# A change to a kernel

A Trainium2 kernel in Tile for eight cores. Each change is traced through the code before it is run; then its result is given, and at the end why.

## The inputs

From the reference program:

~~~python
D_MODEL = 1024
BATCH = 1
SEQ = 512
DEPTH = 1
DA_HEADS = 8
DA_DK = 64
DA_DV = 2 * DA_DK
Q_BLOCK = 128
ML_HEADS = 4
ML_DK = 128
ML_DV = 256
ML_CHUNK = 128
CONV_K = 4
PEER_HEADS = 8
PEER_TOPK = 16
N_KEYS = 128
N_EXPERTS = N_KEYS * N_KEYS
PEER_DKEY = 128
PEER_CHUNK = 128
DA_QK_W = DA_HEADS * 2 * DA_DK
DA_V_W = DA_HEADS * DA_DV
ML_QK_W = ML_HEADS * ML_DK
ML_V_W = ML_HEADS * ML_DV
IN_SIZES = (DA_QK_W, DA_QK_W, DA_V_W, ML_QK_W, ML_QK_W, ML_V_W, ML_V_W,
            ML_HEADS, ML_HEADS, D_MODEL, D_MODEL)
IN_W = sum(IN_SIZES)
ALPHA = (2 * DEPTH) ** 0.25
BETA = (8 * DEPTH) ** -0.25
LN_EPS = 1e-5
kernel_name = "hybrid_diffattn_mlstm_peer_deepnorm_adaln"
~~~

The reference program's inputs, by name, type and shape, before any split over the cores:

~~~text
x: bfloat16 [1, 512, 1024]
c: bfloat16 [1, 1024]
w_ada: bfloat16 [1, 1024, 6144]
b_ada: bfloat16 [1, 6144]
w_in: bfloat16 [1, 1024, 8200]
b_if: bfloat16 [1, 2, 4]
conv_w: bfloat16 [1, 4, 1024]
conv_b: bfloat16 [1, 1024]
da_lambda: bfloat16 [1, 4, 64]
da_subln_g: bfloat16 [1, 128]
ml_norm_g: bfloat16 [1, 1024]
w_br_attn: bfloat16 [1, 1024, 1024]
w_br_mlstm: bfloat16 [1, 1024, 1024]
w_out: bfloat16 [1, 1024, 1024]
ln1_g: bfloat16 [1, 1024]
ln1_b: bfloat16 [1, 1024]
peer_wq: bfloat16 [1, 1024, 1024]
peer_keys: bfloat16 [1, 2, 128, 64]
peer_u: bfloat16 [1, 16384, 1024]
peer_v: bfloat16 [1, 16384, 1024]
ln2_g: bfloat16 [1, 1024]
ln2_b: bfloat16 [1, 1024]
~~~

## The kernel

This version passes the check below. Parts that the changes do not touch are left out, as marked.

~~~python
import math
import numpy as np
import ml_dtypes
import concourse.bass as bass
from concourse import mybir
F32 = mybir.dt.float32
BF = mybir.dt.bfloat16
U32 = mybir.dt.uint32
A = mybir.ActivationFunctionType
O = mybir.AluOpType
X = mybir.AxisListType.X
DBG = None
WARM = 10
WARM2 = 9
U0 = 0
T = 512
D = 1024
G8 = [list(range(8))]
AX = ("core_a", "core_b", "hbm")
ALPHA = 2.0 ** 0.25
EPS = 1e-5
NEG = -1.0e30
OFF = dict(daq=0, dak=1024, dav=2048, mlq=3072, mlk=3584, mlv=4096, mlo=5120,
           mli=6144, mlf=6148, ga=6152, gm=7176)
def input_shard_spec():
    return {
        "peer_u": (None, AX, None),
        "peer_v": (None, AX, None),
    }
def _consts():
    i = np.arange(128)
    eye = np.eye(128, dtype=np.float32)
    mask_n = np.where(i[None, :] <= i[:, None], 0.0, NEG)
    mask_t = np.where(i[:, None] <= i[None, :], 0.0, NEG)
    j16 = np.broadcast_to(np.arange(16)[:, None], (16, 128)).reshape(1, 2048)
    cb = np.concatenate([eye, mask_n, mask_t], 1).astype(ml_dtypes.bfloat16)
    triu = (i[:, None] <= i[None, :]).astype(np.float32)
    pair = 0.5 * ((i[:, None] % 64) == (i[None, :] % 64)).astype(np.float32)
    quad = 0.25 * ((i[:, None] % 32) == (i[None, :] % 32)).astype(np.float32)
    cf = np.concatenate([eye, triu, pair, quad], 1).astype(np.float32)
    code = [j1 * 16 + j2 for j1, n in CAND for j2 in range(n)]
    ci = np.broadcast_to(np.concatenate([i, np.array(code)])[None, :], (128, 178)).astype(np.uint32)
    return cb, cf, np.ascontiguousarray(ci)
CAND = [(0, 16), (1, 8), (2, 5), (3, 4), (4, 3), (5, 2), (6, 2), (7, 2)] + [(j, 1) for j in range(8, 16)]
def kernel(tc, ins, outs):
    nc = tc.nc
    V, S, P, PE = nc.vector, nc.scalar, nc.gpsimd, nc.tensor
    out = outs[0]
    def dump(name, ap):
        if DBG is None:
            return
        t = nc.dram_tensor("dbg_" + name, list(ap.shape), ap.dtype)
        nc.sync.dma_start(t[tuple(slice(None) for _ in ap.shape)], ap)
        DBG["dbg_" + name] = 1
    cbn, cfn, cin = _consts()
# ... lines 56 to 61 left out
    ORD = mybir.DependencyInfo(mybir.DependencyClass.NoSync, mybir.DependencyReason.SCHED_ONLY)
    mm_i = [0]
    SYNC = mybir.DependencyInfo(mybir.DependencyClass.Sync, mybir.DependencyReason.DATA)
    bulk = []
    def load(dst, src, lag=4):
        d = nc.sync.dma_start(out=dst, in_=src)
        if len(bulk) >= lag:
            tc.add_manual_dep(d.ins, bulk[-lag].ins.name, SYNC, reason="bound the queue")
        bulk.append(d)
    def small(dst, src):
        return nc.sync.dma_start(out=dst, in_=src)
    def evac(dst, src):
        mm_i[0] += 1
        if mm_i[0] % 2:
            S.copy(dst, src)
        else:
            V.tensor_copy(dst, src)
    cur = {}
    def open_cc(dsts):
        cur["ctx"] = tc.collective(replica_groups=G8, shared_outs=dsts, sems=len(dsts))
        cur["cc"] = cur["ctx"].__enter__()
        cur["sems"] = list(cur["cc"].sems)
    def close_cc():
        cur["ctx"].__exit__(None, None, None)
    def gather(dst, src, pat="R p f -> S p R f"):
        cc, recv = cur["cc"], cur["sems"].pop(0)
        inc = cc.remote_dma_broadcast_einops(dst, src, remote_sem=recv, repeat=pat)
        cc.wait_inc(recv, inc, acquire=[dst])
    def a2a(dst, src, pat="R P S F -> S P R F"):
        cc, recv = cur["cc"], cur["sems"].pop(0)
        inc = cc.remote_dma_broadcast_einops(dst, src, remote_sem=recv, rearrange=pat)
        cc.wait_inc(recv, inc, acquire=[dst])
    with (
# ... lines 95 to 99 left out
        tc.tile_pool(name="drm", bufs=1, space=bass.MemoryType.DRAM) as drm,
    ):
        def mm_t(bf=False):
            return psm.tile([128, 1024], BF, name="mm") if bf else psm.tile([128, 512], F32, name="mm")
        def tr_t():
            return pst.tile([128, 1024], BF, name="tr")
        def sm_t():
            return pss.tile([128, 512], F32, name="sm")
        cb = kp.tile([128, 384], BF, name="cb")
        cf = kp.tile([128, 512], F32, name="cf")
        cint = kp.tile([128, 178], U32, name="cint")
        cvec = kp.tile([128, 8], BF, name="cvec")
        onesb = kp.tile([1, 512], BF, name="onesb")
        negb = kp.tile([1, 128], BF, name="negb")
        onesf = kp.tile([128, 128], F32, name="onesf")
        mhalf = kp.tile([128, 8], F32, name="mhalf")
# ... lines 116 to 119 left out
        ones2 = kp.tile([2, 1], BF, name="ones2")
# ... lines 121 to 123 left out
        eps2 = kp.tile([1, 2], F32, name="eps2")
# ... lines 125 to 130 left out
        xres = kp.tile([128, 2, 256], BF, name="xres")
        lnr = kp.tile([128, 2, 256], BF, name="lnr")
        lnq = kp.tile([128, 2, 256], BF, name="lnq")
        kn = kp.tile([128, 2, 64], BF, name="kn")
        uT = kp.tile([128, 4, 8, 512], BF, name="uT")
        def u_load(g, lag=2):
            d = nc.sync.dma_start_transpose(out=uT[:, g], in_=ins["peer_u"][0, g * 512:(g + 1) * 512, :])
            tc.add_manual_dep(d.ins, bulk[-lag].ins.name, SYNC, reason="bound the queue")
            bulk.append(d)
        def warm(n):
            wps = mm_t()
            for _ in range(n):
                PE.matmul(wps[:, 0:384], lhsT=ident, rhs=cb[:, 0:384], start=True, stop=True)
        def rsqrt(dst, src):
            P.tensor_tensor(dst, src, mhalf[0:src.shape[0], 0:src.shape[1]], op=O.pow)
        with tc.sbuf_pool(name="ph1", bufs=1) as p1, tc.sbuf_pool(name="ph1b", bufs=2) as p1b:
            wada_src = ins["w_ada"][0].rearrange("(p k) n -> p k n", p=128)
            xs = p1.tile([128, 4, D], BF, name="xs")
            def load_x(tb):
                nc.sync.dma_start(out=xs[:, tb], in_=ins["x"][0, tb * 128:(tb + 1) * 128, :])
# ... lines 151 to 154 left out
            wada1 = p1.tile([128, 8, 256], BF, name="wada1")
            nc.sync.dma_start(out=wada1[:], in_=wada_src[:, :, bass.ds(pid * 256, 256)])
            bada = p1.tile([6, 128], BF, name="bada")
# ... lines 158 to 160 left out
            wn_ = p1.tile([128, 2, D], BF, name="wn")
            wnb = p1.tile([128, 8, 2], BF, name="wnb")
            wn = wn_[:].rearrange("p a d -> p (a d)").rearrange("p (k c) -> p k c", k=8)
            wt = {}
            def load_w(nm, idx):
                wt[nm] = p1.tile([128, 8, 128], BF, name="w_" + nm)
                load(wt[nm][:], win[:, :, bass.ds(idx * 128 + OFF[nm], 128)], 3)
            with nc.allow_non_contiguous_dma(reason="gate columns"):
                load(wnb[:, :, 0:1], win[:, :, bass.ds(head + OFF["mli"], 1)], 2)
                load(wnb[:, :, 1:2], win[:, :, bass.ds(head + OFF["mlf"], 1)], 2)
            load_w("mlq", head)
            load_w("mlk", head)
            small(cf[:], cf_d[:, :])
            cwr = p1.tile([4, 256], BF, name="cwr")
            small(cwr[:, 0:128], ins["conv_w"][0, :, bass.ds(head * 128, 128)])
            small(cwr[:, 128:256], ins["conv_w"][0, :, bass.ds(head * 128 + 512, 128)])
            cbr = p1.tile([1, 256], BF, name="cbr")
            small(cbr[:, 0:128], ins["conv_b"][:, bass.ds(head * 128, 128)])
            small(cbr[:, 128:256], ins["conv_b"][:, bass.ds(head * 128 + 512, 128)])
            bif = p1.tile([128, 2], BF, name="bif")
# ... lines 181 to 186 left out
            lamt = p1.tile([128, 256], BF, name="lamt")
            small(lamt[:], ins["da_lambda"][0].rearrange("a b -> (a b)").partition_broadcast(128))
            grow = p1.tile([2, 128], BF, name="grow")
            small(grow[0:1, :], ins["ml_norm_g"][:, bass.ds(pid * 128, 128)])
            small(grow[1:2, :], ins["da_subln_g"][:, :])
            load_w("mlo", pid)
            cf32 = p1.tile([128, 8], F32, name="cf32")
            th = p1.tile([128, 8], F32, name="cth")
# ... lines 195 to 198 left out
            shl = p1.tile([128, 8, 2], BF, name="shl")
            V.tensor_copy(shl[:, :, 0], th[:])
            V.tensor_sub(shl[:, :, 1], th[:], shl[:, :, 0])
            mods = {nm: kp.tile([128, 8, nj], F32, name=nm) for nm, nj in [("mod1", 2), ("mod2", 4)]}
            yaall = kp.tile([128, 8, 64], BF, name="yaall")
            ymall = kp.tile([128, 8, 128], BF, name="ymall")
            gall = kp.tile([128, 8, 2, 64], BF, name="gall")
            gall_f = gall[:].rearrange("p r a t -> p r (a t)")
            open_cc([mods["mod1"][:]])
            def ada(w, nj, j0, nm, t=None):
                modp = (t or sm_t)()
                for j in range(nj):
                    for k in range(8):
                        PE.matmul(modp[:, 2 * j:2 * j + 2], lhsT=w[:, k, j * 128:(j + 1) * 128], rhs=shl[:, k, :],
                                  start=(k == 0), stop=(k == 7))
                PE.matmul(modp[:, 16:16 + nj], lhsT=bada[:], rhs=ident[0:6, j0:j0 + nj], start=True, stop=True)
                modc = p1.tile([128, nj], F32, name=nm + "c")
                mv = modp[:, 0:2 * nj].rearrange("p (j h) -> p j h", h=2)
                V.reduce_sum(modc[:], mv, axis=X)
                V.tensor_add(modc[:], modc[:], modp[:, 16:16 + nj])
                modall = mods[nm]
                gather(modall[:], modc[:])
                return modall[:].rearrange("p r j -> p (r j)")
            s_sched = tc.manual_schedule(engines={mybir.EngineType.PE, mybir.EngineType.Pool, mybir.EngineType.DVE})
            s_sched.__enter__()
            xh = xs
            sq3 = p1b.tile([128, D], BF, name="p0")
            ag4 = p1.tile([128, 4, 2], F32, name="ag4")
            rs4 = p1.tile([128, 4], F32, name="rs4")
            def x_stats(tb):
                if tb % 2 == 1:
                    acc3 = p1.tile([128, 2], F32, name=f"acc{tb}")
                    S.activation(sq3[:], xs[:, tb], A.Identity, accum_out=acc3[:, 0:1])
                    S.activation(sq3[:], xs[:, tb], A.Square, accum_out=acc3[:, 1:2])
                    V.tensor_scalar(ag4[:, tb], acc3[:], 1.0 / D, None, op0=O.mult)
                    V.scalar_tensor_tensor(ag4[:, tb, 1:2], ag4[:, tb, 0:1], ag4[:, tb, 0:1], ag4[:, tb, 1:2], op0=O.mult, op1=O.subtract, reverse1=True)
                else:
                    st = p1b.tile([128, 2, 6], F32, name="st")
# ... lines 237 to 241 left out
            def x_norm(tb):
                V.tensor_scalar(xh[:, tb], xs[:, tb], ag4[:, tb, 0:1], rs4[:, tb:tb + 1], op0=O.subtract, op1=O.mult)
            hT = p1.tile([128, 8, T], BF, name="hT")
# ... lines 245 to 248 left out
            def x_turn(tb):
                for k in range(8):
                    PE.transpose(tps[k // 2][:, (k % 2) * 512 + tb * 128:(k % 2) * 512 + (tb + 1) * 128],
                                 xh[:, tb, k * 128:(k + 1) * 128], ident)
# ... lines 253 to 266 left out
            sc1p = kp.tile([128, 8], F32, name="sc1p")
            V.tensor_scalar_add(sc1p[:], mod1[:, 8:16], 1.0)
            for k in range(8):
# ... lines 270 to 272 left out
                else:
                    hT_last = V.tensor_scalar(hT[:, k, :], src, sc1p[:, k:k + 1], mod1[:, k:k + 1], op0=O.mult, op1=O.add)
            s_sched.__exit__(None, None, None)
            def after_h(i):
                tc.add_manual_dep(i.ins, hT_last.ins.name, ORD, reason="vector order")
            wada2 = p1.tile([128, 8, 512], BF, name="xs")
            for hh in range(2):
                load(wada2[:, hh * 4:(hh + 1) * 4], wada_src[:, hh * 4:(hh + 1) * 4, bass.ds(pid * 512 + 2048, 512)])
            wg = p1.tile([128, 8, 256], BF, name="wg")
# ... lines 282 to 294 left out
            def load_d(nm, every=0):
                wD[nm] = w16p.tile([128, 8, D], BF, name="w16")
                src = ins[nm][0].rearrange("(k p) n -> p k n", p=128)
                for hh in range(8):
                    load(wD[nm][:, hh:hh + 1], src[:, hh:hh + 1])
                    if every and nm != "peer_wq" and len(smalls) > 8:
                        small(*smalls.pop(0))
            load_d("w_br_attn")
            load_d("w_br_mlstm", 1)
            load_d("w_out", 1)
            def zT(nm):
                ps = mm_t()
                for k in range(8):
                    PE.matmul(ps[:], lhsT=wt[nm][:, k, :], rhs=hT[:, k, :], start=(k == 0), stop=(k == 7))
                return ps
            z_sched = tc.manual_schedule(engines={mybir.EngineType.PE, mybir.EngineType.Pool})
            z_sched.__enter__()
            gif = p1.tile([128, 4, 2], F32, name="gif")
            gps = sm_t()
# ... lines 314 to 319 left out
            biff = p1.tile([128, 2], F32, name="biff")
# ... lines 321 to 323 left out
            ab = p1.tile([128, 4], F32, name="ab")
            V.scalar_tensor_tensor(ab[:], gf, -1.0, gf, op0=O.mult, op1=O.max)
            S.activation(ab[:], ab[:], A.Exp, scale=-1.0)
            S.activation(ab[:], ab[:], A.Ln, bias=1.0)
            lf = p1.tile([128, 4], F32, name="lf")
            V.scalar_tensor_tensor(lf[:], gf, 0.0, ab[:], op0=O.min, op1=O.subtract)
            ex = p1.tile([128, 4], F32, name="ex")
            V.memset(ex[:, 0:1], 0.0)
            V.tensor_tensor_scan(ex[:, 1:4], onesf[:, 0:3], lf[:, 0:3], 0.0, op0=O.mult, op1=O.add)
            qkT, pre_ = {}, {}
            for nm in ["mlq", "mlk"]:
                ps = mlq_ps if nm == "mlq" else zT(nm)
                pre = pre_[nm] = p1.tile([128, 515], BF, name="pre_" + nm)
                V.memset(pre[:, 0:3], 0.0)
                S.copy(pre[:, 3:515], ps[:])
            cw_ps = mm_t()
            for i in range(2):
                PE.matmul(cw_ps[:, i * 5:i * 5 + 4], lhsT=cwr[:, i * 128:(i + 1) * 128], rhs=ident[0:4, 0:4], start=True, stop=True)
                PE.matmul(cw_ps[:, i * 5 + 4:i * 5 + 5], lhsT=cbr[:, i * 128:(i + 1) * 128], rhs=ident[0:1, 0:1], start=True, stop=True)
            cwc = p1.tile([128, 10], F32, name="cwc")
            V.tensor_copy(cwc[:], cw_ps[:, 0:10])
            def conv(nm, ci):
                pre = pre_[nm]
                cv = p1.tile([128, 512], F32, name="cv") if ci else p1.tile([128, 512], F32, name="E0")
                c = lambda j: cwc[:, ci * 5 + j:ci * 5 + j + 1]
                if ci == 0:
                    V.tensor_scalar(cv[:], pre[:, 0:512], c(0), c(4), op0=O.mult, op1=O.add)
                    for j in range(1, 4):
                        V.scalar_tensor_tensor(cv[:], pre[:, j:j + 512], c(j), cv[:], op0=O.mult, op1=O.add)
                else:
                    P.tensor_scalar(cv[:], pre[:, 0:512], c(0), c(4), op0=O.mult, op1=O.add)
                    for j in range(1, 4):
                        cj = p1.tile([128, 512], F32, name="cj")
                        P.tensor_scalar_mul(cj[:], pre[:, j:j + 512], c(j))
                        P.tensor_tensor(cv[:], cv[:], cj[:], op=O.add)
                return cv
            def silu(nm, cv):
                tq = p1.tile([128, 512], F32, name="cj") if nm == "mlk" else p1b.tile([128, 512], F32, name="p1")
                S.activation(tq[:], cv[:], A.Tanh, scale=0.5)
                qkT[nm] = p1.tile([128, 512], BF, name="T_" + nm)
                V.scalar_tensor_tensor(qkT[nm][:], tq[:], 1.0, cv[:], op0=O.add, op1=O.mult)
            cvk = conv("mlk", 1)
            cvq = conv("mlq", 0)
            qT = p1.tile([128, 512], BF, name="qT")
            kT = p1.tile([128, 512], BF, name="kT")
            ps = zT("daq")
            S.mul(qT[:], ps[:], 0.125)
            ps = zT("dak")
            S.copy(kT[:], ps[:])
            cum = sm_t()
            PE.matmul(cum[:, 0:4], lhsT=triu, rhs=lf[:], start=True, stop=False)
            PE.matmul(cum[:, 0:4], lhsT=onesf[:], rhs=ex[:], start=False, stop=True)
            cc_ = p1.tile([128, 4], F32, name="cc_")
            V.tensor_sub(cc_[:], gi, cum[:, 0:4])
            bsb = p1.tile([128, 4], F32, name="bsb")
            V.tensor_sub(bsb[:], gi, cc_[:])
            yaT = p1.tile([128, 8, 64], BF, name="yaT")
            ymT = p1.tile([128, 8, 128], BF, name="ymT")
            P.memset(ymT[:, :, 64:128], 0.0)
            ssq = p1.tile([128, 8], F32, name="ssq")
            s0s = p1.tile([128, 4], F32, name="s0s")
            def scores(qb):
                n = 128 * (qb + 1)
                pr, sm1 = [], None
                for m in range(2):
                    sc = mm_t()
                    PE.matmul(sc[:, 0:n], lhsT=qT[m * 64:(m + 1) * 64, qb * 128:(qb + 1) * 128], rhs=kT[m * 64:(m + 1) * 64, 0:n], start=True, stop=False)
                    PE.matmul(sc[:, n - 128:n], lhsT=ident, rhs=maskN, start=False, stop=True)
                    mx = p1b.tile([128, 1], F32, name=f"mx{m}")
                    V.tensor_reduce(mx[:], sc[:, 0:n], axis=X, op=O.max, negate=True)
                    p = p1b.tile([128, 512], F32, name=f"p{m}")
                    if m == 0:
                        acc = s0s[:, qb:qb + 1]
                    else:
                        sm1 = p1b.tile([128, 1], F32, name="sm1")
                        acc = sm1[:]
                    S.activation(p[:, 0:n], sc[:, 0:n], A.Exp, bias=mx[:], accum_out=acc)
                    pr.append(p)
                return pr, sm1
            a_ins = {}
            def attend_a(qb, pr, sm1):
                n = 128 * (qb + 1)
                V.reciprocal(sm1[:], sm1[:])
                V.tensor_scalar(sm1[:], sm1[:], s0s[:, qb:qb + 1], nlam[:], op0=O.mult, op1=O.mult)
                a = p1b.tile([128, 512], BF, name="a")
                a_ins[qb] = V.scalar_tensor_tensor(a[:, 0:n], pr[1][:, 0:n], sm1[:], pr[0][:, 0:n], op0=O.mult, op1=O.add)
                return a
            def attend_t(qb, a):
                n = 128 * (qb + 1)
                tp = tr_t()
                for kb in range(qb + 1):
                    PE.transpose(tp[:, kb * 128:(kb + 1) * 128], a[:, kb * 128:(kb + 1) * 128], ident)
                aT = p1.tile([128, n], BF, name=f"aT{qb}")
                (S.copy if qb == 3 else V.tensor_copy)(aT[:, 0:n], tp[:, 0:n])
                return aT
            def attend_v(qb, aT):
                for kb in range(qb + 1):
                    PE.matmul(oda[:, qb * 128:(qb + 1) * 128], lhsT=aT[:, kb * 128:(kb + 1) * 128], rhs=vda[:, kb, :], start=(kb == 0), stop=(kb == qb))
            def attend_sq(qb):
                junk = p1b.tile([128, 128], BF, name="junk")
                S.activation(junk[:, 0:128], oda[:, qb * 128:(qb + 1) * 128], A.Square, accum_out=ssq[:, qb:qb + 1])
            vml = p1.tile([128, 4, 129], BF, name="vml")
            vda = p1.tile([128, 4, 128], BF, name="vda")
            V.memset(vml[:, :, 128:129], 1.0)
            def values(tb):
                ps = mm_t()
                for k in range(8):
                    PE.matmul(ps[:, 0:256], lhsT=hT[:, k, tb * 128:(tb + 1) * 128], rhs=wn[:, k, :], start=(k == 0), stop=(k == 7))
                ev = S.copy if tb < 2 else V.tensor_copy
                ev(vda[:, tb, :], ps[:, 128:256])
                ev(vml[:, tb, 0:128], ps[:, 0:128])
            chl = p1.tile([128, 2, 4], BF, name="chl")
            V.tensor_copy(chl[:, 0], cc_[:])
            chi = V.tensor_sub(chl[:, 1], cc_[:], chl[:, 0])
            crow = sm_t()
            for tb in range(4):
                for hl in range(2):
                    PE.matmul(crow[0:1, tb * 128:(tb + 1) * 128], lhsT=chl[:, hl, tb:tb + 1], rhs=ident, start=(hl == 0), stop=(hl == 1))
            lp = p1.tile([128, 2], F32, name="lp")
            ljunk = p1.tile([128, 2, 64], F32, name="ljunk")
            lam4 = lamt[:].rearrange("p (a m d) -> p a m d", a=2, m=2)
            lj = V.tensor_mul(ljunk[:], lam4[:, :, 0, :], lam4[:, :, 1, :])
            tc.add_manual_dep(lj.ins, chi.ins.name, ORD, reason="vector order")
            V.reduce_sum(lp[:], ljunk[:], axis=X)
            nlam = p1.tile([128, 1], F32, name="nlam")
            lpe = p1.tile([128, 2], F32, name="lpe")
            S.activation(lpe[:], lp[:], A.Exp)
            V.scalar_tensor_tensor(nlam[:], lpe[:, 1:2], -0.2, lpe[:, 0:1], op0=O.add, op1=O.subtract)
            st_, aa, aT = {}, {}, {}
            def score(qb):
                st_[qb] = scores(qb)
            def att(qb):
                aa[qb] = attend_a(qb, *st_[qb])
            def tra(qb):
                aT[qb] = attend_t(qb, aa[qb])
            score(3)
            Mr = p1.tile([1, 512], F32, name="Mr")
            V.tensor_tensor_scan(Mr[:], onesf[0:1, 0:1].to_broadcast([1, 512]), crow[0:1, :], 0.0, op0=O.mult, op1=O.max)
            Mhl = p1.tile([1, 2, 512], BF, name="Mhl")
            V.tensor_copy(Mhl[:, 0, :], Mr[:])
            V.tensor_sub(Mhl[:, 1, :], Mr[:], Mhl[:, 0, :])
            score(2)
            values(0)
            silu("mlq", cvq)
            att(3)
            values(1)
            ps = zT("mlo")
            to = p1.tile([128, 512], BF, name="to")
            sgo = p1.tile([128, 512], BF, name="sgo")
            S.activation(to[:], ps[:], A.Tanh, scale=0.5)
            tra(3)
            score(1)
            att(2)
            score(0)
            att(1)
            att(0)
            gates = p1.tile([128, 8, 2, 64], BF, name="gates")
            def gate_z(i):
                ps = mm_t()
                for k in range(8):
                    PE.matmul(ps[:], lhsT=wg[:, k, i * 128:(i + 1) * 128], rhs=hT[:, k, :], start=(k == 0), stop=(k == 7))
                S.activation(gates[:, :, i, :], ps[:].rearrange("p (s t) -> p s t", s=8), A.Tanh, scale=0.5)
            gate_z(0)
            silu("mlk", cvk)
            emp = sm_t()
            for tb in range(4):
                for hl in range(2):
                    PE.matmul(emp[:, tb:tb + 1], lhsT=Mhl[:, hl, tb * 128:(tb + 1) * 128], rhs=onesb[0:1, 0:1], start=(hl == 0), stop=(hl == 1))
            emt = p1.tile([128, 4], F32, name="emt")
            emi = V.tensor_add(emt[:], bsb[:], emp[:, 0:4])
            tc.add_manual_dep(emi.ins, a_ins[0].ins.name, ORD, reason="vector order")
            S.activation(emt[:], emt[:], A.Exp, scale=-1.0)
            bps = mm_t()
            for hl in range(2):
                PE.matmul(bps[:], lhsT=negb[:], rhs=Mhl[:, hl, :], start=(hl == 0), stop=(hl == 1))
            PT = p1.tile([128, 4, 512], BF, name="PT")
            Es = []
            for j in range(4):
                n = 512 - 128 * j
                E = p1.tile([128, n], F32, name=f"E{j}")
                S.activation(E[:], bps[:, j * 128:512], A.Exp, bias=cc_[:, j:j + 1])
                P.affine_select(out=E[:, 0:128], in_=E[:, 0:128], pattern=[[1, 128]], compare_op=O.is_ge, fill=0.0, base=0, channel_multiplier=-1)
                Es.append(E)
            tra(2)
            values(2)
            tra(1)
            values(3)
            tra(0)
            def pt_block(j):
                n = 512 - 128 * j
                sp = mm_t()
                PE.matmul(sp[:, 0:n], lhsT=qkT["mlk"][:, j * 128:(j + 1) * 128], rhs=qkT["mlq"][:, j * 128:512], start=True, stop=True)
                V.scalar_tensor_tensor(PT[:, j, j * 128:512], sp[:, 0:n], 0.25 * 128 ** -0.5, Es[j][:], op0=O.mult, op1=O.mult)
            pt_block(0)
            pt_block(1)
            gml = p1.tile([128, 2], F32, name="gml")
            gmp = emp
            PE.matmul(gmp[:, 8:10], lhsT=grow[:], rhs=ident[0:2, 0:2], start=True, stop=True)
            V.tensor_scalar_mul(gml[:, 0:1], gmp[:, 8:9], 0.5)
            V.tensor_scalar_mul(gml[:, 1:2], gmp[:, 9:10], 0.8)
            oda = sm_t()
            for qb in range(4):
                attend_v(qb, aT[qb])
            for qb in range(4):
                attend_sq(qb)
            sa = p1.tile([128, 4], F32, name="sa")
            V.scalar_tensor_tensor(s0s[:], s0s[:], EPS, s0s[:], op0=O.mult, op1=O.mult)
            V.scalar_tensor_tensor(sa[:], ssq[:, 0:4], 1.0 / 128, s0s[:], op0=O.mult, op1=O.add)
            rsqrt(sa[:], sa[:])
            pt_block(2)
            pt_block(3)
            gate_z(1)
            V.tensor_scalar(sgo[:], to[:], 1.0, gml[:, 0:1], op0=O.add, op1=O.mult)
            open_cc([yaall[:], ymall[:], gall_f, mods["mod2"][:]])
            nums, ybs = [], []
            nq = p1.tile([128, 4], F32, name="nq")
            def num(tb):
                nu = mm_t()
                for j in range(tb + 1):
                    PE.matmul(nu[:, 0:129], lhsT=PT[:, j, tb * 128:(tb + 1) * 128], rhs=vml[:, j, :], start=(j == 0), stop=(j == tb))
                nums.append(nu)
                junk = p1b.tile([128, 128], BF, name="junk")
                S.activation(junk[:, 0:128], nu[:, 0:128], A.Square, accum_out=ssq[:, 4 + tb:5 + tb])
                V.tensor_copy(nq[:, tb:tb + 1], nu[:, 128:129])
                yb = p1.tile([128, 128], BF, name=f"yb{tb}")
                V.tensor_copy(yb[:], nu[:, 0:128])
                ybs.append(yb)
            def den():
                V.scalar_tensor_tensor(nq[:], nq[:], -1.0, nq[:], op0=O.mult, op1=O.max)
                V.tensor_max(nq[:], nq[:], emt[:])
                V.scalar_tensor_tensor(nq[:], nq[:], 0.5 * EPS, nq[:], op0=O.mult, op1=O.mult)
                V.scalar_tensor_tensor(nq[:], ssq[:, 4:8], 1.0 / 256, nq[:], op0=O.mult, op1=O.add)
                V.tensor_copy(dhl[:, 0], nq[:])
                V.tensor_sub(dhl[:, 1], nq[:], dhl[:, 0])
            dhl = p1.tile([128, 2, 4], BF, name="dhl")
            tpm = tr_t()
            for tb in range(4):
                num(tb)
            den()
            warm(6)
            tp = tr_t()
            yan = p1.tile([128, 4, 128], BF, name="yan")
            V.tensor_tensor(yan[:], oda[:].rearrange("p (q d) -> p q d", q=4), sa[:].unsqueeze(2).to_broadcast([128, 4, 128]), op=O.mult)
            for qb in range(4):
                PE.transpose(tp[:, qb * 128:(qb + 1) * 128], yan[:, qb], ident)
            V.tensor_scalar_mul(yaT[:].rearrange("p s t -> p (s t)"), tp[:, 0:512], gml[:, 1:2])
            a2a(yaall[:], yaT[:])
            for tb in range(4):
                PE.transpose(tpm[:, tb * 128:(tb + 1) * 128], ybs[tb][:], ident)
            V.tensor_mul(ymT[:, :, 0:64], tpm[:, 0:512].rearrange("p (s t) -> p s t", s=8), sgo[:].rearrange("p (s t) -> p s t", s=8))
            dn = mm_t()
            for tb in range(4):
                PE.matmul(dn[0:2, tb * 128:(tb + 1) * 128], lhsT=dhl[:, :, tb], rhs=ident, start=True, stop=True)
            S.copy(ymT[0:2, :, 64:128], dn[0:2, :].rearrange("p (s t) -> p s t", s=8))
            a2a(ymall[:], ymT[:])
            a2a(gall_f, gates[:].rearrange("p s a t -> p s (a t)"))
            mod2 = ada(wada2, 4, 2, "mod2", mm_t)
            m2hl = kp.tile([128, 2, 32], BF, name="m2hl")
            rowsq = kp.tile([128, 3, 256], F32, name="rowsq")
            def mod_row(q):
                rp = mm_t()
                for j in range(2):
                    for hl in range(2):
                        for dq in range(4):
                            c = q * 8 + dq * 2 + j
                            PE.matmul(rp[dq * 32:(dq + 1) * 32, j * 128:(j + 1) * 128], lhsT=m2hl[:, hl, c:c + 1].to_broadcast([128, 32]), rhs=ident,
                                      start=(hl == 0), stop=(hl == 1), tile_position=(0, dq * 32))
                S.activation(rowsq[:, q, :], rp[:, 0:256], A.Identity, scale=(0.5 if q == 0 else 1.0), bias=(1.0 if q == 2 else 0.0))
            close_cc()
            ymv = ymall[:].rearrange("p (a b) c -> p a b c", b=2)
            load_d("peer_wq", 1)
            while smalls:
                small(*smalls.pop(0))
        with tc.sbuf_pool(name="ph2b", bufs=4, reuse_waits="tile") as p2b, tc.sbuf_pool(name="ph2", bufs=1, reuse_waits="tile") as p2:
            gate4 = gall[:].rearrange("p (a g) b t -> p a g b t", g=2)
            pa = mm_t()
            warm(9)
            for j in range(8):
                for r in range(8):
                    PE.matmul(pa[:, j * 64:(j + 1) * 64], lhsT=wD["w_br_attn"][:, r, j * 128:(j + 1) * 128], rhs=yaall[:, r, :], start=(r == 0), stop=(r == 7))
                if j == 3:
                    rp = sm_t()
                    for r in range(8):
                        PE.matmul(rp[r // 2 % 2 * 64:r // 2 % 2 * 64 + 64, r // 4:r // 4 + 1], lhsT=ymall[0:2, r, 64:128], rhs=ones2[:], start=(r % 2 == 0), stop=(r % 2 == 1))
                    rn = kp.tile([128, 2], F32, name="rn")
                    V.tensor_copy(rn[:], rp[:, 0:2])
                    rsqrt(rn[:], rn[:])
                    rhl = kp.tile([128, 2, 2], BF, name="rhl")
                    V.tensor_copy(rhl[:, 0], rn[:])
                    rhi = V.tensor_sub(rhl[:, 1], rn[:], rhl[:, 0])
            irep = p2.tile([128, 128, 16], BF, name="irep")
            P.iota(irep[:], pattern=[[1, 128], [0, 16]], base=0, channel_multiplier=0, allow_small_or_imprecise_dtypes=True)
            j16 = p2b.tile([128, 16, 128], BF, name="t4k")
            P.iota(j16[:], pattern=[[1, 16], [0, 128]], base=0, channel_multiplier=0, allow_small_or_imprecise_dtypes=True)
            warm(1)
            rb = mm_t()
            for h in range(4):
                for hl in range(2):
                    PE.matmul(rb[:, h * 64:(h + 1) * 64], lhsT=rhl[:, hl, h // 2:h // 2 + 1].to_broadcast([128, 128]), rhs=ident[:, h % 2 * 64:h % 2 * 64 + 64], start=(hl == 0), stop=(hl == 1))
            warm(5)
            ymn = kp.tile([128, 8, 64], BF, name="ymn")
            ymni = V.tensor_tensor(ymn[:].rearrange("p (a b) t -> p a b t", b=2), ymv[:, :, :, 0:64],
                            rb[:, 0:256].rearrange("p (a t) -> p a t", a=4).unsqueeze(2).to_broadcast([128, 4, 2, 64]), op=O.mult)
            m2i = V.tensor_copy(m2hl[:, 0], mod2)
            tc.add_manual_dep(m2i.ins, ymni.ins.name, ORD, reason="vector order")
            V.tensor_sub(m2hl[:, 1], mod2, m2hl[:, 0])
            ya_ = p2.tile([128, 8, 64], F32, name="ya_")
            yai = V.scalar_tensor_tensor(ya_[:].rearrange("p (a b) t -> p a b t", b=2), gate4[:, :, 0], 1.0, pa[:].rearrange("p (a b t) -> p a b t", a=4, b=2), op0=O.add, op1=O.mult)
            tc.add_manual_dep(yai.ins, ymni.ins.name, ORD, reason="vector order")
            ym_ = p2.tile([128, 8, 64], F32, name="ym_")
            yT = p2.tile([128, 8, 64], BF, name="yT")
            for jh in range(2):
                js = slice(jh * 4, jh * 4 + 4)
                pm = mm_t()
                for j in range(4):
                    for r in range(8):
                        PE.matmul(pm[:, j * 64:(j + 1) * 64], lhsT=wD["w_br_mlstm"][:, r, (jh * 4 + j) * 128:(jh * 4 + j + 1) * 128], rhs=ymn[:, r, :], start=(r == 0), stop=(r == 7))
                ymi = V.scalar_tensor_tensor(ym_[:, js].rearrange("p (a b) t -> p a b t", b=2), gate4[:, jh * 2:jh * 2 + 2, 1], 1.0, pm[:, 0:256].rearrange("p (a b t) -> p a b t", a=2, b=2), op0=O.add, op1=O.mult)
                if jh:
                    tc.add_manual_dep(ymi.ins, yti.ins.name, SYNC, reason="order")
                yti = V.tensor_add(yT[:, js], ya_[:, js], ym_[:, js])
            mod_row(0)
            po = [mm_t(), mm_t()]
            for h in range(2):
                for k in range(8):
                    for dq in range(4):
                        PE.matmul(po[h][dq * 32:(dq + 1) * 32, 0:256], lhsT=yT[:, k, h * 32:(h + 1) * 32], rhs=wD["w_out"][:, k, dq * 256:(dq + 1) * 256],
                                  start=(k == 0), stop=(k == 7), tile_position=(0, dq * 32))
            class LNorm:
                def __init__(self, nm, src, st=None):
                    self.nm, self.src = nm, src
                    if st is None:
                        st = p2.tile([128, 6], F32, name=nm + "st")[:]
                        V.bn_stats(st, src)
                    self.ag = p2.tile([128, 2], F32, name=nm + "ag")
                    V.bn_aggr(self.ag[:], st)
                    V.scalar_tensor_tensor(self.ag[:, 1:2], self.ag[:, 0:1], self.ag[:, 0:1], self.ag[:, 1:2], op0=O.mult, op1=O.add)
                def mix(self):
                    pp = self.pp = sm_t()
                    PE.matmul(pp[:, 0:2], lhsT=onesf[0:1, :], rhs=eps2[:], start=True, stop=False)
                    PE.matmul(pp[:, 0:2], lhsT=quadf, rhs=self.ag[:], start=False, stop=True)
                def apply(self, dst, g, b):
                    mu = p2.tile([128, 2], F32, name=self.nm + "mu")
                    V.tensor_copy(mu[:], self.pp[:, 0:2])
                    var = p2.tile([128, 1], F32, name=self.nm + "var")
                    V.scalar_tensor_tensor(var[:], mu[:, 0:1], mu[:, 0:1], mu[:, 1:2], op0=O.mult, op1=O.subtract, reverse1=True)
                    rsqrt(var[:], var[:])
                    sc = p2b.tile([128, 256], F32, name="scr")
                    V.scalar_tensor_tensor(sc[:], self.src, mu[:, 0:1], g, op0=O.subtract, op1=O.mult)
                    return V.scalar_tensor_tensor(dst, sc[:], var[:], b, op0=O.mult, op1=O.add)
            keysT = p2.tile([128, 128], BF, name="keysT")
            u1 = p2.tile([128, 2, 256], F32, name="u1")
            x1q = p2.tile([128, 2, 256], F32, name="x1q")
            h2 = p2.tile([128, 2, 256], BF, name="h2")
            h2T = p2.tile([128, 2, 8, 32], BF, name="h2T")
            h2t = p2.tile([128, 2, 8, 256], BF, name="h2all")
            h2v = h2t[:].rearrange("p h r (k t) -> p h r k t", k=8)
            def resid(h):
                V.tensor_mul(u1[:, h], po[h][:, 0:256], rowsq[:, 0, :])
                V.scalar_tensor_tensor(u1[:, h], xres[:, h], ALPHA, u1[:, h], op0=O.mult, op1=O.add)
                return LNorm(f"l1{h}", u1[:, h])
            l1, l2 = {}, {}
            l1[0] = resid(0)
            tp = tr_t()
            PE.transpose(tp[:, 0:128], kn[:].rearrange("n a d -> n (a d)"), ident)
            S.copy(keysT[:], tp[:, 0:128])
            mod_row(1)
            warm(2)
            l1[0].mix()
            l1[1] = resid(1)
            mod_row(2)
            warm(5)
            l1[0].apply(x1q[:, 0], lnr[:, 0, :], lnr[:, 1, :])
            l1[1].mix()
            warm(4)
            l2[0] = LNorm("l20", x1q[:, 0])
            l1[1].apply(x1q[:, 1], lnr[:, 0, :], lnr[:, 1, :])
            l2[0].mix()
            l2[1] = LNorm("l21", x1q[:, 1])
            gsend = [w16p.tile([128, 8, 16, 64], BF, name="w16")[:].rearrange("p s e t -> p (s e t)").rearrange("p (h s e t) -> p h s e t", h=2, s=8, e=16)][0]
            grecv = [w16p.tile([128, 8, 16, 64], BF, name="w16")[:].rearrange("p s e t -> p (s e t)").rearrange("p (h s e t) -> p h s e t", h=2, s=8, e=16)][0]
            def send_h2(h):
                tp = tr_t()
                for j in range(2):
                    PE.transpose(tp[:, j * 128:(j + 1) * 128], h2[:, h, j * 128:(j + 1) * 128], ident)
                S.copy(h2T[:, h].rearrange("p (q j) t -> p j q t", j=2), tp[:, 0:256].rearrange("p (j q t) -> p j q t", j=2, q=4))
                gather(h2t[:, h], h2T[:, h].rearrange("p k t -> p (k t)"))
            l2[0].apply(h2[:, 0], rowsq[:, 2, :], rowsq[:, 1, :])
# ... lines 712 to 726 left out
            qpT = p2.tile([128, 8, 64], BF, name="qpT")
            S.copy(qpT[:].rearrange("p h t -> p (h t)"), pq[:])
            actT = w16p.tile([128, 16, 512], BF, name="w16")
            act_first, act_ps = [], {}
            def act_block(e, h=None, mid=None):
                if h != 1:
                    act_ps[e] = mm_t()
                ps = act_ps[e][:].rearrange("p (r h t) -> p h r t", r=8, h=2)
                for kk in range(8):
                    w = uT[:, e // 4, kk, (e % 4) * 128:(e % 4 + 1) * 128]
                    if mid and kk == 6:
                        mid()
                    if h is None:
                        mm_ins = PE.matmul(ps, lhsT=w, rhs=h2v[:, :, :, kk, :], start=(kk == 0), stop=(kk == 7))
                    else:
                        mm_ins = PE.matmul(ps[:, h], lhsT=w, rhs=h2v[:, h, :, kk, :], start=(kk == 0), stop=(kk == 7))
                    if not act_first:
                        act_first.append(mm_ins.ins.name)
                if h != 0:
                    S.activation(actT[:, e, :], act_ps[e][:], A.Gelu)
            a_sched = tc.manual_schedule(engines={mybir.EngineType.Activation})
            a_sched.__enter__()
            act_block(0, 0)
            ss = p2.tile([128, 2, 4, 128], U32, name="ss")
            sv = p2.tile([128, 2, 4, 16], F32, name="sv")
# ... lines 752 to 767 left out
            siu = p2.tile([128, 2, 4, 16], U32, name="siu")
            V.tensor_scalar(siu[:], sv[:].bitcast(U32), 127, None, op0=O.bitwise_and)
            sirep = p2b.tile([128, 16, 8, 16], BF, name="t4k")
            S.copy(sirep[:], siu[:].rearrange("p a g j -> p j (a g)").unsqueeze(3).to_broadcast([128, 16, 8, 16]))
            act_block(3)
            cand = p2.tile([128, 4, 50], F32, name="cand")
# ... lines 774 to 782 left out
            cv = p2.tile([128, 4, 16], F32, name="cv")
# ... lines 784 to 788 left out
            ef = p2.tile([128, 4, 16], F32, name="ef")
            V.tensor_tensor(ef[:], cv[:], cv[:, :, 0:1].to_broadcast([128, 4, 16]), op=O.subtract)
            S.activation(ef[:], ef[:], A.Exp)
            jj = p2.tile([128, 2, 4, 16], U32, name="jj")
            V.tensor_scalar(jj[:, 0], cv[:].bitcast(U32), 255, 4, op0=O.bitwise_and, op1=O.logical_shift_right)
            V.tensor_scalar(jj[:, 1], cv[:].bitcast(U32), 15, None, op0=O.bitwise_and)
            jf = p2.tile([128, 128], BF, name="jf")
            V.tensor_copy(jf[:], jj[:].rearrange("p i g k -> p (i g k)"))
            eq = p2b.tile([128, 16, 128], BF, name="t4k")
# ... lines 798 to 801 left out
            vals = p2.tile([128, 192], BF, name="vals")
            V.tensor_tensor(vals[:, 0:128], eq[:, 0], eq[:, 1], op=O.add)
            es = p2.tile([128, 4], F32, name="es")
# ... lines 805 to 808 left out
            vsel = p2.tile([128, 3, 64], BF, name="vsel")
            def sel():
                vps = sm_t()
                for hh in range(2):
                    for q in range(3):
                        PE.matmul(vps[hh * 64:(hh + 1) * 64, q * 64:(q + 1) * 64], lhsT=vals[:, q * 64:(q + 1) * 64], rhs=ident[:, hh * 64:(hh + 1) * 64], start=True, stop=True)
                V.tensor_copy(vsel[:].rearrange("p q t -> p (q t)"), vps[:, 0:192])
            def g_chunk(q):
                oa = p2b.tile([128, 128, 16], BF, name="t4k")
                ob = p2b.tile([128, 128, 16], BF, name="t4k")
# ... lines 819 to 841 left out
            for e in range(14, 16):
                act_block(e)
            a_sched.__exit__(None, None, None)
            z_sched.__exit__(None, None, None)
            close_cc()
            vt = p2.tile([128, 16, D], BF, name="vt")
            vsrc = ins["peer_v"][0].rearrange("(e p) d -> p e d", p=128)
            for q in range(16):
                d = nc.sync.dma_start(out=vt[:, q:q + 1], in_=vsrc[:, q:q + 1])
                tc.add_manual_dep(d.ins, bulk[-4].ins.name, SYNC, reason="after the exchange")
                bulk.append(d)
            wTt = w16p.tile([128, 2, 16, 256], BF, name="w16")
# ... lines 854 to 859 left out
            yfb = w16p.tile([128, 2, 2, 2048], BF, name="w16")
# ... lines 861 to 869 left out
            oall = p2.tile([128, 2, 8, 256], BF, name="h2all")
            f3 = lambda ap: ap.rearrange("p r a t -> p r (a t)")
            open_cc([f3(yfr[0][0]), f3(yfr[0][1]), f3(yfr[1][0]), oall[:, 0], f3(yfr[1][1]), f3(yfr[1][2])] + [oall[p:p + 32, 1] for p in range(0, 128, 32)])
            def chunk(ps, h, dc, es):
                for e in es:
                    PE.matmul(ps[:, 0:256], lhsT=vt[:, e, dc * 128:(dc + 1) * 128], rhs=wTt[:, h, e, :], start=(e == 0), stop=(e == 15))
            def put(ps, h, i, a):
                dc = pieces[h][i][a]
                src, g = ps[:, 0:256].rearrange("p (s t) -> p s t", s=8), mod2[:, 24 + dc:25 + dc]
                S.activation(yfT[h][i][:, :, a, :], src, A.Copy, scale=g)
            def send(h, i):
                a2a(f3(yfr[h][i]), f3(yfT[h][i]))
            def piece(h, i, mid=None):
                for a, dc in enumerate(pieces[h][i]):
                    if a == 1 and mid:
                        mid()
                    ps = mm_t()
                    chunk(ps, h, dc, range(16))
                    put(ps, h, i, a)
                send(h, i)
            o1 = p2.tile([128, 2, 256], F32, name="o1")
            ost = p2.tile([128, 2, 2, 6], F32, name="ost")
            ob_ = p2.tile([128, 2, 256], BF, name="ob_")
            ys = {}
            def reduce_piece(h, i):
                for a, dc in enumerate(pieces[h][i]):
                    dq, j = dc // 2, dc % 2
                    for r in range(8):
                        red = PE.matmul(ys[h][dq * 32:(dq + 1) * 32, j * 128:(j + 1) * 128], lhsT=yfr[h][i][:, r, a, :], rhs=ident, start=(r == 0), stop=(r == 7), tile_position=(0, dq * 32))
                return red
            def stats(h, j):
                cs = slice(j * 128, (j + 1) * 128)
                V.scalar_tensor_tensor(o1[:, h, cs], x1q[:, h, cs], ALPHA, ys[h][:, cs], op0=O.mult, op1=O.add)
                V.bn_stats(ost[:, h, j, :], o1[:, h, cs])
            late = []
            def finish(h):
# ... lines 906 to 910 left out
                for dq in range(4):
                    if h == 1 and dq % 1 == 0:
                        ps = slice(dq * 32, dq * 32 + 32)
                        gather(oall[ps, h], ob_[ps, h])
                    eng = nc.sync if dq % 2 == 0 else nc.scalar
                    d = eng.dma_start(out=out[0].rearrange("(r h t) d -> h t r d", r=8, h=2)[h][:, :, dq * 256:(dq + 1) * 256], in_=oall[dq * 32:(dq + 1) * 32, h])
                    if h == 0:
                        late.append(d)
            f_sched = tc.manual_schedule(engines={mybir.EngineType.PE})
            f_sched.__enter__()
            ps4 = [mm_t() for _ in range(4)]
            for a in range(4):
# ... lines 923 to 932 left out
            def second():
                reduce_piece(0, 1)
                stats(0, 1)
# ... lines 936 to 943 left out
            for d in late:
                tc.add_manual_dep(d.ins, red.ins.name, SYNC, reason="after the last exchange")
            stats(1, 1)
            finish(1)
            close_cc()
            f_sched.__exit__(None, None, None)
~~~

## The check

Each version is built for the chip and then run in the instruction-level simulator with its race detector on. The run must end, and the outputs must be finite and agree with the reference within bounds. A version can fail by a data race, a semaphore race, a deadlock, NaN or inf, wrong values, a read of memory that it has not written, or a refusal by the build. The simulator fills memory that was never written with NaN and refuses most reads of bytes that still belong to an earlier tile. Tile gives a tile its slot at its first write; tiles of one tag take their slots in the order in which the code first writes them, while other ready work may be reordered; a deadlock over slots is found when the kernel is built.

## Change 1, to the kernel above

~~~diff
--- before.py
+++ after.py
@@ -456,25 +456,27 @@
                 aa[qb] = attend_a(qb, *st_[qb])
             def tra(qb):
                 aT[qb] = attend_t(qb, aa[qb])
+            y_sched = tc.manual_schedule(engines={mybir.EngineType.DVE, mybir.EngineType.Activation})
+            y_sched.__enter__()
             score(3)
             Mr = p1.tile([1, 512], F32, name="Mr")
             V.tensor_tensor_scan(Mr[:], onesf[0:1, 0:1].to_broadcast([1, 512]), crow[0:1, :], 0.0, op0=O.mult, op1=O.max)
+            score(2)
             Mhl = p1.tile([1, 2, 512], BF, name="Mhl")
             V.tensor_copy(Mhl[:, 0, :], Mr[:])
+            values(0)
+            att(3)
             V.tensor_sub(Mhl[:, 1, :], Mr[:], Mhl[:, 0, :])
-            score(2)
-            values(0)
+            values(1)
+            att(2)
+            ps = zT("mlo")
+            tra(3)
+            score(1)
+            score(0)
             silu("mlq", cvq)
-            att(3)
-            values(1)
-            ps = zT("mlo")
             to = p1.tile([128, 512], BF, name="to")
             sgo = p1.tile([128, 512], BF, name="sgo")
             S.activation(to[:], ps[:], A.Tanh, scale=0.5)
-            tra(3)
-            score(1)
-            att(2)
-            score(0)
             att(1)
             att(0)
             gates = p1.tile([128, 8, 2, 64], BF, name="gates")
@@ -483,15 +485,14 @@
                 for k in range(8):
                     PE.matmul(ps[:], lhsT=wg[:, k, i * 128:(i + 1) * 128], rhs=hT[:, k, :], start=(k == 0), stop=(k == 7))
                 S.activation(gates[:, :, i, :], ps[:].rearrange("p (s t) -> p s t", s=8), A.Tanh, scale=0.5)
+            silu("mlk", cvk)
             gate_z(0)
-            silu("mlk", cvk)
             emp = sm_t()
             for tb in range(4):
                 for hl in range(2):
                     PE.matmul(emp[:, tb:tb + 1], lhsT=Mhl[:, hl, tb * 128:(tb + 1) * 128], rhs=onesb[0:1, 0:1], start=(hl == 0), stop=(hl == 1))
             emt = p1.tile([128, 4], F32, name="emt")
             emi = V.tensor_add(emt[:], bsb[:], emp[:, 0:4])
-            tc.add_manual_dep(emi.ins, a_ins[0].ins.name, ORD, reason="vector order")
             S.activation(emt[:], emt[:], A.Exp, scale=-1.0)
             bps = mm_t()
             for hl in range(2):
@@ -575,6 +576,7 @@
             for tb in range(4):
                 PE.matmul(dn[0:2, tb * 128:(tb + 1) * 128], lhsT=dhl[:, :, tb], rhs=ident, start=True, stop=True)
             S.copy(ymT[0:2, :, 64:128], dn[0:2, :].rearrange("p (s t) -> p s t", s=8))
+            y_sched.__exit__(None, None, None)
             a2a(ymall[:], ymT[:])
             a2a(gall_f, gates[:].rearrange("p s a t -> p s (a t)"))
             mod2 = ada(wada2, 4, 2, "mod2", mm_t)
~~~

### Trace

1. The diff, hunk by hunk.
   - Hunk 1 opens `y_sched`, which puts DVE and Activation under manual order, inside `z_sched` (PE, Pool).
   - Still in hunk 1, the order becomes score(3), scan, score(2), values(0), att(3), `Mhl` low half, values(1), att(2), `zT("mlo")`, tra(3), score(1), score(0), silu("mlq"), `to`, att(1), att(0). The tags touched include `p0`, `p1`, `a`, `mx0`, `mx1`, `sm1` in `p1b`, `mm` and `tr` in PSUM, and `Mr`/`Mhl`.
   - Hunk 2 moves silu("mlk") ahead of gate_z(0) (tag `cj`) and drops the manual dependency from `a_ins[0]` to `emi`.
   - Hunk 3 closes `y_sched` after the `S.copy` into `ymT`.

2. `Mhl`. The scan writes `Mr`, `V.tensor_copy(Mhl[:, 0, :], Mr[:])` follows, and `V.tensor_sub(Mhl[:, 1, :], ...)` comes after att(3). Both halves are written before the emp and bps matmuls read them. Tile tracks these reads and supplies the semaphores, so the moved lines add no race.

3. Dropped dependency. It had class NoSync and reason "vector order". `emi` reads `bsb` and `emp`, neither written by `a_ins[0]`. The manual DVE order now places att(0) before `emi`. No data edge is lost.

4. Tag `a`, two slots. att(3) takes one, att(2) the other. tra(3) reads the first on PE before att(1) writes the third tile. att(0) needs the slot of att(2), released by the transposes of tra(2). On PE those follow gate_z(0), emp and bps. Do those matmuls wait on a DVE instruction behind att(0)? They read `hT`, `wg` and `Mhl`, all written earlier. No such wait appears in the operands. The `mm` and `sm` slot counts are left out, so the PSUM side of this is not settled, nor is the `mm` slot of `zT("mlo")`, whose reader now follows four score tiles.

5. Tag `p1` in `p1b`, printed as `tc.sbuf_pool(name="ph1b", bufs=2) as p1b`. `scores` writes `p = p1b.tile([128, 512], F32, name=f"p{m}")`; for m = 1 the name is `p1`. `silu` for mlq takes `p1b.tile([128, 512], F32, name="p1")`. Do they share slots? The kernel shares storage by name elsewhere (`xs` for `wada2`, `E0` for a convolution buffer, `w16`), so both use the same two slots.

6. Old order of `p1` writes: score(3), score(2), silu, score(1), score(0). silu's tanh waited for att(3), written after it, but DVE and Activation were not manual there. The scheduler could put att(3) before silu's vector instruction, as att(3) needs nothing from silu.

7. New order of `p1` writes, by hand.
   - score(3) takes slot 0 and score(2) takes slot 1.
   - att(3) reads `pr[1]` of score(3) in its `V.scalar_tensor_tensor(a[:, 0:n], pr[1][:, 0:n], ...)`; slot 0 is free.
   - att(2) frees slot 1 likewise.
   - score(1) takes slot 0 and score(0) takes slot 1, both on Activation before silu.
   - silu("mlq") needs a third live `p1` tile for `S.activation(tq[:], cv[:], A.Tanh, scale=0.5)`. Slot 0 is held until att(1), slot 1 until att(0).

8. Can att(1) or att(0) run before silu finishes? DVE order is now the written one. silu's `V.scalar_tensor_tensor(qkT[nm][:], tq[:], 1.0, cv[:], ...)` precedes att(1) and att(0). It reads `tq`, so it waits for the tanh. The tanh waits for a slot that att(1) or att(0) releases, and both sit behind that vector instruction. The cycle is tanh, then qkT on DVE, then att(1), then back to tanh.

9. Could the tanh take a slot before score(1)? Activation is manual too, so the Exp writes of score(1) and score(0) precede it, and tiles of one tag are first written in code order. Any free-slot choice gives the same result, since both slots are live. Nothing closes the suspicion.

10. Remaining places. silu("mlk") takes tag `cj` in `p1`, whose earlier readers are the Pool adds of conv, all earlier in code. `E0` is written by the later exponential loop after silu("mlq") has read `cv`. Neither adds a fault ahead of step 8.

11. Weighing. The `p1` cycle rests on the printed `bufs=2`, the shared name and the two manual engines, and holds on every schedule that keeps their order. The `mm` question is only possible. No race or wrong value can come first, because the slot wait cannot be satisfied when the kernel is built. The forecast is a deadlock over slots, found at build.

Verdict before the run: it deadlocks (chance of passing: 4 in 100).

### Result

The version deadlocked.

~~~text
concourse.bass_interp.DeadlockException: Deadlock detected!
Tile p1_635 (needed by I-636, InstActivation from kernel.py::362) is waiting for a slot of tag 'p1' (without tag= or offset=, a tile's tag is its name) of pool 'ph1b' (bufs=2); all of that tag's slots are held by p1_617, p1_632.
If the tiles on a line above must be live at the same time, raise bufs= for their tag or give some of them another tag.
Core 0, ins I-638, InstTensorScalarPtr from kernel.py::364 deadlocked waiting for instruction I-636, InstActivation from kernel.py::362 to complete in instruction I-638
Core 0, ins I-641, InstActivation from kernel.py::479 deadlocked waiting for instruction I-636, InstActivation from kernel.py::362 to start in instruction I-641
Core 0, ins I-642, InstReciprocal from kernel.py::406 deadlocked waiting for instruction I-638, InstTensorScalarPtr from kernel.py::364 to start in instruction I-642
Core 0, ins I-643, InstTensorScalarPtr from kernel.py::407 deadlocked waiting for instruction I-642, InstReciprocal from kernel.py::406 to complete in instruction I-643
Core 0, ins I-645, InstTensorScalarPtr from kernel.py::409 deadlocked waiting for instruction I-643, InstTensorScalarPtr from kernel.py::407 to complete in instruction I-645
Core 0, ins I-646, InstReciprocal from kernel.py::406 deadlocked waiting for instruction I-645, InstTensorScalarPtr from kernel.py::409 to start in instruction I-646
Core 0, ins I-647, InstTensorScalarPtr from kernel.py::407 deadlocked waiting for instruction I-646, InstReciprocal from kernel.py::406 to complete in instruction I-647
Core 0, ins I-649, InstTensorScalarPtr from kernel.py::409 deadlocked waiting for instruction I-647, InstTensorScalarPtr from kernel.py::407 to complete in instruction I-649
Core 0, ins I-649, InstTensorScalarPtr from kernel.py::409 deadlocked waiting for instruction I-645, InstTensorScalarPtr from kernel.py::409 to start in instruction I-649
Core 0, ins I-652, InstActivation from kernels/tile_ow
~~~

## Trying a fix

Steps 7 and 8 found it. The message's I-636 is silu's tanh for `mlq`, needing `p1_635`; `p1_617` and `p1_632` are the tiles of score(1) and score(0). I-638 is its vector reader, and I-642, the reciprocal of att(1), waits behind it.

~~~diff
--- before.py
+++ after.py
@@ -474,9 +474,9 @@
             score(1)
             score(0)
-            silu("mlq", cvq)
             to = p1.tile([128, 512], BF, name="to")
             sgo = p1.tile([128, 512], BF, name="sgo")
             S.activation(to[:], ps[:], A.Tanh, scale=0.5)
             att(1)
+            silu("mlq", cvq)
             att(0)
             gates = p1.tile([128, 8, 2, 64], BF, name="gates")
~~~

With silu after att(1), the tanh takes the slot that score(1) gave up, and DVE reaches att(1) first. att(1) needs the `a` slot read by tra(3), already issued. att(0) needs tra(2), behind gate_z(0), emp and bps on PE, none of which waits for silu or att(0). `E0` is still rewritten after silu reads it. No space is added. The left-out PSUM slot counts remain the risk; four `mm` slots would suffice. Chance of passing: 88 in 100.

The patched version passed the check.

The run confirms that moving silu from its place ahead of att(1) to one behind it breaks the cycle, and that the left-out PSUM slot counts allow this order; the patched version was not run on a chip. The patch cures the fault and keeps both manual engines. It gives up one part of the written order: silu's tanh now waits for att(1). Placing silu between att(3) and score(1) would, by the same slot count, also serve.

## Why change 1 failed

The rule, from the message and the code, is that, once all slots of its tag are held, a tile gets a slot only when a holder is released; if the last reader of every holder stands behind the waiting tile's own reader on an engine in manual order, none is released. One holder that can be released first is enough: in the patched version att(0) still stands behind silu's vector instruction, but att(1) does not. In the first kernel silu was also written ahead of the att that freed its slot, but there DVE and Activation were not under manual order, so att(3) could go first.

The trace in hindsight. Steps 5, 7 and 8 decided it, and they hold: the shared name, both slots held by score(1) and score(0), and the vector instruction of silu ahead of att(1). Step 9 closed the escape through Activation order. The recount agrees: two slots and five `p1` tiles, with silu's the fifth both after the change and in the patched version, where att(1) comes before it. Step 4 left the `mm` slots open because their count lies in left-out lines. The patched version keeps the same order of `zT("mlo")`, score(1), score(0) and `to`, and the same place of tra(2), so that order does build; the doubt is settled for it. The dropped `emi` dependency of step 3 is also absent there, with no complaint from the check.

To carry over. When a change puts an engine under manual order or moves a tile's writer or reader on one, list that tag's first writes in code order and check that, for each new tile that finds all slots held, at least one holder's last reader can run without anything that waits for the new tile. Names repeated inside helper functions count as the same tag when the tiles come from the same pool.
